# A change to a kernel

A Trainium2 kernel in raw Bass. Each change is traced through the code before it is run; then its result is given, and at the end why.

## The inputs

From the reference program:

~~~python
D_MODEL = 1024
BATCH = 1
SEQ = 256
DEPTH = 1
N_META = 16
CHUNK = 128
PAD_FRONT = CHUNK - N_META
D_MIX = D_MODEL
RET_HEADS = 4
RET_DK = D_MIX // 2 // RET_HEADS
RET_DV = D_MIX // 2 // RET_HEADS
MLSTM_HEADS = 4
MLSTM_DH = D_MIX // 2 // MLSTM_HEADS
CONV_K = 5
N_EXPERTS = 16
EC_CAPACITY = 2
D_FF = 128 * ((8 * D_MODEL // 3 + 127) // 128)
ROPE_BASE = 10000.0
EPS = 1e-6
NEG = -1e30
RET_QK = RET_HEADS * RET_DK
RET_V = RET_HEADS * RET_DV
ML_W = MLSTM_HEADS * MLSTM_DH
N_GATES = 4 * MLSTM_HEADS
PROJ_SIZES = (RET_QK, RET_QK, RET_V, RET_V, ML_W, ML_W, ML_W, ML_W, N_GATES)
PROJ_COLS = sum(PROJ_SIZES)
SPLIT_AT = tuple(int(s) for s in np.cumsum(PROJ_SIZES)[:-1])
DEPTH_2 = 2
N_EVEN = (DEPTH_2 + 1) // 2
N_ODD = DEPTH_2 // 2
NEG_INF = -1e30
Q_BLOCK = 128
FOX_WIDTH = D_MODEL // 2
FOX_HEAD_DIM = 64
FOX_HEADS = FOX_WIDTH // FOX_HEAD_DIM
SC_WIDTH = D_MODEL - FOX_WIDTH
SC_GROUPS = SC_WIDTH // 64
SC_K = 3
LRU_WIDTH = D_MODEL
LRU_BW = 256
RG_CONV_K = 4
def setup_inputs(seed=0):
    out = dict(first_inputs(seed))
    for name, value in second_inputs(seed + 1).items():
        if name != "x":
            out[name + "_2"] = value
    return out
def setup_inputs(seed=0):
    import zlib
    import numpy as np
    out = dict(_drawn_inputs(seed))
    spreads = {}
    factors = {'conv_b': 4.062,
     'g_mix_post_2': 2.719,
     'g_cross_pre_2': 3.533,
     'g_cross_post_2': 3.046,
     'g_ffn_pre_2': 2.792,
     'g_ffn_post_2': 4.259,
     'c_conv_b_2': 4.679,
     'c_b_a_2': 60.135,
     'c_b_i_2': 23.503}
    for name, (base, spread) in spreads.items():
        noise = np.random.default_rng([zlib.crc32(name.encode()), seed]).standard_normal(out[name].shape)
        drawn = base * np.exp(spread * noise) if base else spread * noise
        out[name] = jnp.asarray(drawn.astype(out[name].dtype))
    for name, factor in factors.items():
        out[name] = (out[name] * factor).astype(out[name].dtype)
    return out
~~~

## The kernel

This version passes the check below. Parts that the changes do not touch are left out, as marked.

~~~python
from contextlib import ExitStack
import numpy as np
import concourse.bass as bass
from concourse import mybir
P = 128
F32 = mybir.dt.float32
F32R = mybir.dt.float32r
U32 = mybir.dt.uint32
ALU = mybir.AluOpType
ACT = mybir.ActivationFunctionType
AX = mybir.AxisListType
D = 1024
# ... lines 13 to 16 left out
TT = (T + P - 1) // P
ROWS = [min(P, T - P * i) for i in range(TT)]
H = 4
EXP = 16
# ... lines 21 to 52 left out
def constants():
# ... lines 54 to 56 left out
    c["ident"] = np.eye(P, dtype=f)
# ... lines 58 to 62 left out
    half = 64
    inv = 10000.0 ** (-np.arange(half, dtype=f) / half)
# ... lines 65 to 91 left out
def build(nc, t, out, upto=99):
    with ExitStack() as ctx:
# ... lines 94 to 99 left out
        def S(name):
            if name not in sems:
                sems[name] = ctx.enter_context(nc.semaphore(name))
            return sems[name]
        bank = [ctx.enter_context(nc.psum_tensor(f"bank{i}", [P, 512], F32)) for i in range(8)]
        W = sb("weight_ring", SLOTS * SLOT)
        ident = sb("ident", P)
# ... lines 107 to 128 left out
        def tiles(ap, n):
            return ap.rearrange("p (t n) -> p t n", t=n)
# ... lines 131 to 181 left out
        aff = z(TT * EXP, 24896)
# ... lines 183 to 248 left out
                self.last[bank_no] = (taker, self.taken[taker])
                return len(self.entries) - 1
        pj = Projections()
        A_FIRST = [pj.add(k % 2, "act") for k in range(32)]
        A_OUT = [pj.add(k % 4, "dve") for k in range(8)]
        if True:
            C = {}
            for L in range(2):
                if L == 0:
                    for k in range(12):
                        C["ab", k] = pj.add(k % 4, "act")
                    for k in range(4):
                        C["mix_out", 0, k] = pj.add(k % 4, "act")
                else:
                    for k in range(5):
                        C["c_in", k] = pj.add(k % 4, "act")
                    for k in range(8):
                        C["c_gates", k] = pj.add(k % 4, "act")
                    for k in range(5, 8):
                        C["c_in", k] = pj.add(k % 4, "act")
                    for k in range(4):
                        C["mix_out", 1, k] = pj.add(k % 4, "act")
                for k in range(4):
                    C["xq", L, k] = pj.add(k % 4, "act")
                for k in range(4):
                    C["xo", L, k] = pj.add(k % 4, "act")
                for k in range(FT // 2):
                    C["gate", L, k] = pj.add((2 * k) % 4, "dve")
                    C["up", L, k] = pj.add((2 * k + 1) % 4, "dve")
                for k in range(4):
                    C["down", L, k] = pj.add(k, "act")
        chunk_used = []
        for name, c in C_CHUNKS:
            L = int(name[-1]) if name[-1].isdigit() else None
            if name == "ab":
                entry = C["ab", c]
            elif name in ("ab_out", "c_out"):
                entry = C["mix_out", 0 if name == "ab_out" else 1, c]
            elif name == "c_in":
                entry = C["c_in", (c + 4) % 8]
            elif name in ("c_a", "c_i"):
                entry = C["c_gates", 3 if name == "c_a" else 7]
            elif name[:-1] == "down" and c < FT // 2 - 1:
                chunk_used.append((S("ffn_down_used"), L * (FT // 2 - 1) + c + 1))
                continue
            elif name[:-1] == "down":
                entry = C["down", L, 3]
            else:
                entry = C[name[:-1], L, c]
            chunk_used.append((S("proj_ready"), entry + 1))
        c_index = {key: k for k, key in enumerate(C_CHUNKS)}
        def is_split(k):
            name, c = C_CHUNKS[k]
            if name == "c_in":
                return c in (5, 6, 7, 0)
            return {"ab": 1 <= c <= 5, "ab_out": True, "c_out": True, "xq": c > 0, "xo": True, "gate": c > 0,
                    "up": True, "down": True}.get(name.rstrip("01"), False)
        split_chunks = [k for k in range(len(C_CHUNKS)) if is_split(k)]
        split_index = {k: n for n, k in enumerate(split_chunks)}
        POOL_TILES = 5
        def raw_slot(k):
            return W[:, (k % CSLOTS) * SLOT:(k % CSLOTS + 1) * SLOT]
        highs = rounded("weights_high_ring", "weight_ring", CSLOTS * SLOT, PSLOTS * SLOT)
        lows = rounded("weights_low_ring", "weight_ring", (CSLOTS + PSLOTS) * SLOT, PSLOTS * SLOT)
        x_high = rounded("input_high", "weight_ring", (CSLOTS + 2 * PSLOTS) * SLOT, SLOT)
        x_low_ffn = rounded("input_low_ffn", "squares", 0, SLOT)
        x_low_pre = rounded("input_low_pre", "arena", 12288, SLOT)
        x_low_out = rounded("input_low_out", "arena", 14336, SLOT)
        def part(ring, n):
            return ring[:, (n % PSLOTS) * SLOT:(n % PSLOTS + 1) * SLOT]
        def chunk_landed(eng, key):
            k = c_index[key]
            s = k % CSLOTS
            eng.wait_ge(landed(s), 16 * (A_USES[s] + B_USES[s] + k // CSLOTS + 1))
            return s
        def taken_after(who, k):
            return sum(1 for e in pj.entries[:k + 1] if e[1] == who)
        def pe_bank_free(pe, k):
            before = pj.entries[k][2]
            if before:
# ... lines 329 to 334 stand in the diff
        def _(sp):
            x, meta = t["x"][0], t["meta_tokens"]
            xt = tiles(xtok, TT)
            sp.dma_start(xt[0:META, 0, :], meta).then_inc(S("x_landed"), 16)
            sp.dma_start(xt[META:P, 0, :], x[0:P - META, :]).then_inc(S("x_landed"), 16)
            sp.dma_start(xt[:, 1, :], x[P - META:2 * P - META, :]).then_inc(S("x_landed"), 16)
            sp.dma_start(xt[0:META, 2, :], x[2 * P - META:SEQ, :]).then_inc(S("x_landed"), 16)
            w_in = t["w_in"][0].rearrange("(t p) n -> p t n", p=P)
            w_out = t["w_out"][0].rearrange("(t p) n -> p t n", p=P)
            sp.dma_start(tiles(GW[:], KT), w_in[:, :, 4096:4112]).then_inc(S("gate_w_landed"), 16)
            for tile, group in enumerate(VEC_ROWS):
                for name, n in group:
                    at = VEC_AT[name][1]
                    src = t[name]
                    flat = src.rearrange(" ".join("abc"[:len(src.shape)]) + " -> (" + " ".join("abc"[:len(src.shape)]) + ")") \
                        if len(src.shape) > 1 else src
                    sp.dma_start(vrow[at:at + n, tile * P:(tile + 1) * P],
                                   flat.rearrange("(r f) -> r f", f=P)).then_inc(S("vec_landed"), 16)
            sp.wait_ge(S("vec_landed"), 16 * sum(len(g) for g in VEC_ROWS))
            for k, (name, c) in enumerate(A_CHUNKS):
                if k >= SLOTS:
                    sp.wait_ge(S("proj_ready"), 2 * (k - SLOTS + 1))
                src = w_in if name == "w_in" else w_out
                sp.dma_start(tiles(W[:, (k % SLOTS) * SLOT:(k % SLOTS + 1) * SLOT], KT),
                             src[:, :, 256 * c:256 * c + 256]).then_inc(landed(k % SLOTS), 16)
            sp.dma_start(tiles(RW[:], KT), t["w_router"][0].rearrange("(t p) n -> p t n", p=P))\
              .then_inc(S("router_w_landed"), 16)
            if upto < 2:
                return
            sp.wait_ge(S("gates_ready"), 2)
            sp.dma_start(tiles(GW[:, 0:64], KT), t["ab_w_in_2"][0].rearrange("(t p) n -> p t n", p=P)[:, :, 1536:1544])\
              .then_inc(S("fox_w_landed"), 16)
            def expert_slot(s):
                return W[:, s * DFF:(s + 1) * DFF]
            mem = t["mem_2"][0].rearrange("(i p) n -> p i n", p=P)
            def last_a_use(s):
                lo, hi = s * DFF // SLOT, ((s + 1) * DFF - 1) // SLOT
                return max(max(k for k in range(NA) if k % SLOTS == a) for a in range(lo, min(hi, SLOTS - 1) + 1)) + 1
            def gate_load(e, s):
                src = t["w_gate"][0][bass.ds(e, 1)].rearrange("a (t p) n -> t p (a n)", p=P)
                sp.dma_start(expert_slot(s), src[s]).then_inc(landed(s), 16)
            def up_load(e, s):
                src = t["w_up"][0][bass.ds(e, 1)].rearrange("a (t p) n -> t p (a n)", p=P)
                sp.dma_start(expert_slot(s), src[s]).then_inc(landed(s), 16)
            def down_load(e, s):
                src = t["w_down"][0][bass.ds(e, 1)].rearrange("a (p j) n -> p (a j n)", p=P)
                sp.dma_start(expert_slot(s), src[:, s * DFF:(s + 1) * DFF]).then_inc(landed(s), 16)
            def kv_load(e):
                L, c = e // 8, e % 8
                for half in range(2):
                    src = t["w_xkv_2"].rearrange("l (t p) (h c n) -> p l h c t n", p=P, h=2, n=P)
                    src = src[:, bass.ds(L, 1), half, bass.ds(c, 1)]
                    sp.dma_start(tiles(kvw[:], KT)[:, :, half * P:(half + 1) * P],
                                 src.rearrange("p l c t n -> p (l c t) n")).then_inc(S("kv_landed"), 16)
            def rest_of_expert(e):
                for s in range(ESLOTS):
                    sp.wait_ge(S("gate_used"), 8 * e + s + 1)
                    up_load(e, s)
                for s in range(ESLOTS):
                    sp.wait_ge(S("up_used"), 8 * e + s + 1)
                    down_load(e, s)
            for s in range(ESLOTS):
                sp.wait_ge(S("proj_ready"), 2 * last_a_use(s))
                gate_load(0, s)
            sp.wait_ge(S("proj_ready"), 2 * NA)
            sp.dma_start(tiles(memtok, 2), mem).then_inc(S("mem_landed"), 16)
            kv_load(0)
            rest_of_expert(0)
            with sp.Fori(1, EXP) as e:
                for s in range(ESLOTS):
                    sp.wait_ge(S("down_used"), 8 * e - 8 + s + 1)
                    gate_load(e, s)
                sp.wait_ge(S("kv_used"), e)
                kv_load(e)
                rest_of_expert(e)
            if upto < 3:
                return
            def chunk_source(name, c):
                col = slice(256 * c, 256 * c + 256)
                if name == "ab":
# ... lines 415 to 451 left out
        def _(pool):
# ... lines 453 to 464 left out
            for n in range(H * TT):
# ... lines 466 to 470 left out
                blk = dec[0:ROWS[i], h, i, P * i:P * i + ROWS[i]]
                pool.tensor_tensor(blk, blk, ident[0:ROWS[i], 0:ROWS[i]], ALU.add).then_inc(S("decay_ready"), 1)
# ... lines 473 to 501 left out
        def _(pe):
# ... lines 503 to 531 left out
            for i in range(KT):
                if i >= 4:
                    pe.wait_ge(S("xt_taken_act" if i % 2 == 0 else "xt_taken_dve"), i // 2 - 1)
                for j in range(TT):
                    last = pe.transpose(bank[i % 4][:, P * j:P * j + ROWS[j]], xt[0:ROWS[j], j, P * i:P * i + P],
                                        ident[0:ROWS[j], 0:ROWS[j]])
                last.then_inc(S("xt_ready"), 1)
            pe.wait_ge(S("vec_landed"), 16 * sum(len(g) for g in VEC_ROWS))
            for j, n in enumerate(VEC_COUNT):
                last = pe.transpose(bank[4][:, P * j:P * j + n], vrow[0:n, P * j:P * j + P], ident[0:n, 0:n])
# ... lines 542 to 565 left out
            def values_to_tokens(src, dst_bank):
                s3 = tiles(src, H)
                for j in range(TT):
                    for h in range(H):
                        last = pe.transpose(bank[dst_bank + j][0:ROWS[j], P * h:P * h + P],
                                            s3[:, h, P * j:P * j + ROWS[j]], ident[:])
# ... lines 572 to 588 left out
            for j in range(TT):
                last = pe.transpose(bank[3][0:ROWS[j], 8 * j:8 * j + 8], Bb[0:8, P * j:P * j + ROWS[j]], ident[0:8, 0:8])
# ... lines 591 to 593 left out
            def scores(q, k, gate, sem):
                pe.wait_ge(*gate)
                for j in range(TT):
                    last = pe.matmul(bank[4 + j][0:ROWS[j], 0:T], k[:, P * j:P * j + ROWS[j]], q, start=True, stop=True)
# ... lines 598 to 615 left out
            for n in range(8):
# ... lines 617 to 626 left out
                for j in order:
                    lo, hi = span(d, j)
                    pe.matmul(bank[2][:, lo:hi], mv3[0:ROWS[j], j, P * h:P * h + P], pt[0:ROWS[j], j, lo:hi],
                              start=(j == order[0]), stop=(j == order[-1]))
                for j in order:
                    lo, hi = span(d, j)
                    last = pe.matmul(bank[3][0:8, lo:hi], into[0:ROWS[j], 8 * r:8 * r + 8], pt[0:ROWS[j], j, lo:hi],
# ... lines 634 to 636 left out
                    scores(qk[:, h + 1, :], qk[:, H + h + 1, :], (S("m_probs"), n + 1), "m_scores")
            pe.wait_ge(S("recip_ready"), 1)
            for r in range(8):
                if r >= 2:
                    pe.wait_ge(S("recip_taken"), r - 1)
                else:
                    pe.wait_ge(S("num_taken"), 8)
                pe.matmul(bank[2 + r % 2][:, 0:T], pick[0:8, P * r:P * r + P], rowt[0:8, :], start=True, stop=True)\
                    .then_inc(S("recip_bcast"), 1)
            def head_mean(src, first_bank):
                s3 = tiles(src, H)
                for h in range(H):
                    last = pe.matmul(bank[first_bank + h][:, 0:T], ones[:], s3[:, h, :], start=True, stop=True)
                last.then_inc(S("hn_mean"), 1)
            def head_variance(sq, first_bank, n):
                sq3 = tiles(sq, H)
                pe.wait_ge(S("hn_squares"), n + 1)
                for h in range(H):
                    last = pe.matmul(bank[first_bank + h][:, 0:T], ones[:], sq3[:, h, :], start=True, stop=True)
                last.then_inc(S("hn_var"), 1)
            rq3, rk3, rv3 = tiles(rqT, H), tiles(rkT, H), tiles(rv, TT)
            pe.wait_ge(S("rot_out"), 8)
            pe.wait_ge(S("args_ready"), 8)
            for h in range(H):
                scores(rq3[:, h, :], rk3[:, h, :], (S("m_probs"), 8) if h == 0 else (S("r_probs"), h), "r_scores")
                if h == 0:
                    pe.wait_ge(S("hm_ready"), 1)
                    pe.wait_ge(S("proj_taken_act"), 32)
                    head_mean(HM, 0)
                if h == 2:
                    head_variance(hm_squares, 0, 0)
                pt = tiles(SQ[:, (h % 2) * 816:(h % 2 + 1) * 816], TT)
                pe.wait_ge(S("r_probs"), h + 1)
                if h:
                    pe.wait_ge(S("ret_taken"), h)
                for j in range(TT):
                    last = pe.matmul(bank[7][:, 0:T], rv3[0:ROWS[j], j, P * h:P * h + P], pt[0:ROWS[j], j, :],
                                     start=(j == 0), stop=(j == TT - 1))
                last.then_inc(S("ret_ready"), 1)
            pe.wait_ge(S("ret_taken"), H)
            head_mean(RET, 4)
            def out_part(n, first, end):
                k = 16 + n // 2
                if n % 2 == 0 and first == H:
                    chunk_a(k)
                if first == H:
                    pe_bank_free(pe, A_OUT[n])
                w = tiles(W[:, (k % SLOTS) * SLOT:(k % SLOTS + 1) * SLOT], KT)
                for i in range(first, end):
                    if n == 0 and i < H:
                        pe.wait_ge(S("y_ready"), 2 + i)
                    last = pe.matmul(bank[pj.entries[A_OUT[n]][0]][:, 0:T], w[:, i, P * (n % 2):P * (n % 2) + P], u3[:, i, :],
                                     start=(i == H), stop=(i == H - 1))
                if first == 0:
                    last.then_inc(S("proj_ready"), 1)
            pe.wait_ge(S("y_ready"), 1)
            for n in range(4):
                if n == 2:
                    head_variance(SQ[:, 0:H * T], 4, 1)
                out_part(n, H, KT)
            for n in range(KT):
                if n >= 4:
                    out_part(n, H, KT)
                out_part(n, 0, H)
                if n >= 3 and n % 2 == 1:
                    norm_part((n - 3) // 2, T)
            norm_part(3, T)
            if upto < 2:
                return
            pe.wait_ge(S("router_w_landed"), 16)
            rw = tiles(RW[:], KT)
            u23 = tiles(u2, KT)
            for i in range(KT):
                pe.wait_ge(S("norm_out"), 8 + i + 1)
                last = pe.matmul(bank[4][0:EXP, 0:T], rw[:, i, :], u23[:, i, :], start=(i == 0), stop=(i == KT - 1))
            last.then_inc(S("router_ready"), 1)
            pe.wait_ge(S("logits_taken"), 1)
            for j in range(TT):
                last = pe.transpose(bank[4][0:ROWS[j], 16 * j:16 * j + 16], logitsT[0:EXP, P * j:P * j + ROWS[j]], ident[0:EXP, 0:EXP])
            last.then_inc(S("router_ready"), 1)
# ... lines 717 to 723 stand in the diff
            pe.wait_ge(S("mem_landed"), 16)
            m3 = tiles(memtok, 2)
            for b in range(4):
                pe.wait_ge(S("utok_taken"), b + 1)
                for i in range(2):
                    for j in range(2):
# ... lines 730 to 741 stand in the diff
                last = pe.matmul(bank[5 + b][:, 0:272], ones[0:EXP, :], spread[0:EXP, 272 * b:272 * b + 272], start=True, stop=True)
            pe.transpose(bank[4][:, 0:EXP], idx2[0:EXP], ident[0:EXP, 0:EXP])
            pe.transpose(bank[4][:, EXP:2 * EXP], val2[0:EXP], ident[0:EXP, 0:EXP]).then_inc(S("choice_ready"), 1)
            ut3, ste3 = tiles(utok, TT), tiles(STe, TT)
            xs3 = tiles(xs, KT)
            mw3, kw3 = tiles(mwork, KT), tiles(kvw, KT)
            def gather():
                for i in range(KT):
                    for j in range(TT):
                        last = pe.matmul(bank[6][:, CAP * i:CAP * i + CAP], ut3[0:ROWS[j], j, P * i:P * i + P],
                                         ste3[0:ROWS[j], j, :], start=(j == 0), stop=(j == TT - 1))
                last.then_inc(S("xs_ready"), 1)
            def hidden(e, first_bank, sem, use):
                for s in range(ESLOTS):
                    if use == 2:
                        scatter(e, s)
                    pe.wait_ge(landed(s), 48 * e + 16 * (A_USES[s] + use))
                    w = W[:, s * DFF:(s + 1) * DFF].rearrange("p (f j) -> p f j", j=FT)
                    for c, (lo, hi) in enumerate(HCHUNKS):
                        for half in range(2):
                            last = pe.matmul(bank[first_bank + c][MPAD * half:MPAD * half + MPAD, 0:(hi - lo) * HF],
                                             xs3[:, s, :], w[:, lo:hi, HF * half:HF * half + HF],
                                             start=(s == 0), stop=(s == ESLOTS - 1), skip_group_check=True)
                    last.then_inc(S(sem), 1)
            def scatter(e, i):
                if i == 0:
                    pe.wait_ge(S("y_taken"), e + 1)
                    pe.wait_ge(S("se_ready"), e + 1)
                    pe.wait_ge(S("kv_taken"), e + 1)
                else:
                    pe.wait_ge(S("scatter_taken"), 8 * e + i)
                r, c = MPAD * (i // 4), P * (i % 4)
                pe.matmul(bank[7][:, 0:T], ys[r:r + MPAD, c:c + P], Se[r:r + MPAD, :], start=True, stop=True)\
                    .then_inc(S("scatter_ready"), 1)
            pe.wait_ge(S("xs_pads"), 1)
            pe.wait_ge(S("gather_ready"), TT)
            pe.wait_ge(S("ste_ready"), 1)
            gather()
            hid3 = th.rearrange("p (f j) -> p f j", j=HF)
            with pe.Fori(0, EXP) as e:
                pe.wait_ge(S("xs_taken"), e + 1)
                hidden(e, 0, "gate_used", 1)
                hidden(e, 3, "up_used", 2)
                pe.wait_ge(S("scatter_taken"), 8 * e + 8)
                pe.wait_ge(S("kv_landed"), 32 * e + 32)
                pe.wait_ge(S("mwork_ready"), e + 1)
                for i in range(KT):
                    pe.matmul(bank[7][:, 0:256], kw3[:, i, 0:P], mw3[:, i, :], start=(i == 0), stop=(i == KT - 1))
                for m in range(2):
                    for i in range(KT):
                        last = pe.matmul(bank[7][:, 256 + P * m:256 + P * m + P], mw3[:, i, P * m:P * m + P], kw3[:, i, P:2 * P],
                                         start=(i == 0), stop=(i == KT - 1))
                last.then_inc(S("kv_used"), 1)
                pe.wait_ge(S("ste_ready"), e + 2)
                gather()
                pe.wait_ge(S("hid_ready"), 3 * e + 3)
                for j in range(HF):
                    last = pe.transpose(bank[j // 4][:, P * (j % 4):P * (j % 4) + P], hid3[:, :, j], ident[:])
                    if j % 4 == 3 or j == HF - 1:
                        last.then_inc(S("hidT_ready"), 1)
                pe.wait_ge(S("xs_taken"), e + 2)
                slots = 0
                for j in range(FT):
                    if j < HF and j % 4 == 0:
                        pe.wait_ge(S("hidT_taken"), 3 * e + j // 4 + 1)
                    while slots <= DOWN_SLOT[j]:
                        pe.wait_ge(landed(slots), 48 * e + 16 * (A_USES[slots] + 3))
                        slots += 1
                    at = P * (j % HF) + MPAD * (j // HF)
                    for half in range(2):
                        last = pe.matmul(bank[6][MPAD * half:MPAD * half + MPAD, :], hidT[:, at:at + MPAD],
                                         W[:, j * D + 512 * half:j * D + 512 * half + 512],
                                         start=(j == 0), stop=(j == FT - 1), skip_group_check=True)
                    if j + 1 in DOWN_END:
                        last.then_inc(S("down_used"), 1)
            for i in range(KT):
                scatter(EXP, i)
            if upto < 3:
                return
            pe.wait_ge(S("scatter_taken"), 8 * (EXP + 1))
# ... lines 822 to 827 left out
            def pair(key, entry, moving, fresh=False, halves=(0, 1)):
# ... lines 829 to 831 left out
                for half in halves:
                    last = column_tile(entry, s, P * half, moving, 256, at=256 * half, wait=False, done=False,
                                       fresh=outs[0] - 8 if fresh and half == 0 else None)
# ... lines 835 to 846 left out
            def transpose_probs(n, src):
# ... lines 848 to 850 left out
                for qi in range(2):
                    for m in range(2):
                        last = pe.transpose(bank[7][:, 256 * m + P * qi:256 * m + P * qi + P],
                                            src[:, 256 * qi + P * m:256 * qi + P * m + P], ident[:])
# ... lines 855 to 869 left out
            def pair3(key, entry, x_low):
# ... lines 871 to 873 left out
                for half in range(2):
                    c = slice(P * half, P * half + P)
                    last = three_passes(bank[pj.entries[entry][0]][:, 256 * half:256 * half + 256],
# ... lines 877 to 883 left out
            for L in range(2):
# ... lines 885 to 937 left out
                else:
# ... lines 939 to 944 left out
                    for k in range(8):
# ... lines 946 to 951 left out
                        for half in range(2):
                            for i in range(2):
                                last = pe.matmul(bank[k % 4][:, 256 * half:256 * half + 256], w[:, 2 * b + i, P * half:P * half + P],
# ... lines 955 to 1024 left out
            for n in range(4):
                j, half = n // 2, n % 2
                for i in range(4):
                    last = pe.transpose(bank[n][:, P * i:P * i + P], x3[:, 4 * half + i, P * j:P * j + P], ident[:])
                last.then_inc(S("out_ready"), 1)
        @block.scalar
        def _(act):
# ... lines 1032 to 1057 left out
            act.dma_start(ident[:], t["ident"]).then_inc(S("ident_landed"), 16)
# ... lines 1059 to 1066 left out
            for i in range(0, KT, 2):
                act.wait_ge(S("xt_ready"), i + 1)
                act.activation(ht3[:, i, :], bank[i % 4][:, 0:T], ACT.Copy).then_inc(S("xt_taken_act"), 1)
# ... lines 1070 to 1095 left out
            def take(k, dst, func=ACT.Copy, scale=1.0, src=None):
# ... lines 1097 to 1100 left out
            def values(dst, first, count):
                d3 = tiles(dst, TT)
                for j in range(TT):
                    act.wait_ge(S("values_ready"), count + j + 1)
                    act.activation(d3[0:ROWS[j], j, :], bank[4 + j][0:ROWS[j], :], ACT.Copy).then_inc(S("values_taken"), 1)
            act.wait_ge(S("pads_ready"), 2)
            mv_T, mo_T, rq_T, rk_T, rv_T, rg_T = (tiles(x, H) for x in (mvT, moT, rqT, rkT, rvT, rgT))
            for k in range(12):
                if k < 8:
                    take(k, qkp[:, k, PAD:PAD + T])
                else:
                    take(k, mv_T[:, k - 8, :])
                decay(k)
                if 2 <= k < 10:
                    act.wait_ge(S("conv_ready"), k - 1)
                    act.activation(sq8[:, k - 2, :], qk[:, k - 2, :], ACT.Tanh, scale=0.5).then_inc(S("conv_tanh"), 1)
            act.wait_ge(S("xt_ready"), KT)
            values(mv, 4, 0)
            for k in range(12, 24):
                dst = (rq_T, rk_T, rv_T)[(k - 12) // 4][:, k % 4, :]
                take(k, dst, scale=float(P) ** -0.5 if k < 16 else 1.0)
            values(rv, 4, TT)
            act.wait_ge(S("stab_ready"), 1)
            act.activation(Mr[0:8], Mr[0:8], ACT.Exp, scale=-1.0).then_inc(S("floor_ready"), 1)
            act.wait_ge(S("decay_ready"), H * TT)
            num3 = tiles(NUM, 8)
            def unit_exps(n):
                h, d = n // 2, n % 2
                pt = tiles(SQ[:, (n % 2) * 816:(n % 2 + 1) * 816], TT)
                act.wait_ge(S("args_ready"), n + 1)
                for j in range(TT):
                    lo, hi = (P * j, T) if d == 0 else (0, min(T, P * (j + 1)))
                    last = act.activation(pt[0:ROWS[j], j, lo:hi], pt[0:ROWS[j], j, lo:hi], ACT.Exp, scale=-1.0)
                last.then_inc(S("unit_exps"), 1)
            unit_exps(0)
            for n in range(8):
                h, d = n // 2, n % 2
                if n < 7:
                    unit_exps(n + 1)
                k = 24 + n
                if k < 28:
                    take(k, mo_T[:, k - 24, :], ACT.Tanh, 0.5)
                else:
                    take(k, rg_T[:, k - 28, :])
                act.wait_ge(S("num_ready"), n + 1)
                act.activation(num3[:, 4 * d + h, :], bank[2][:, 0:T], ACT.Copy).then_inc(S("num_taken"), 1)
            act.wait_ge(S("proj_taken_act"), 32)
            act.activation(QK[:, 0:H * T], rgT, ACT.Tanh, scale=0.5).then_inc(S("rg_tanh"), 1)
            log_exp_set()
            def hn_squares(src, sq, n):
                act.wait_ge(S("hn_centred"), n + 1)
                act.activation(sq, src, ACT.Square).then_inc(S("hn_squares"), 1)
            def hn_rstd(dst, first_bank, n):
                act.wait_ge(S("hn_var"), n + 1)
                ln = tiles(dst, H)
                for h in range(H):
                    last = act.activation(ln[:, h, :], bank[first_bank + h][:, 0:T], ACT.Ln, bias=eps, scale=1.0 / P)
                after(last)
                act.activation(dst, dst, ACT.Exp, scale=-0.5).then_inc(S("hn_rstd"), 1)
            ret3 = tiles(RET, H)
            for h in range(H):
                if h == 1:
                    hn_squares(HM, hm_squares, 0)
                if h == 3:
                    hn_rstd(hm_rstd, 0, 0)
                act.wait_ge(S("ret_ready"), h + 1)
                act.activation(ret3[:, h, :], bank[7][:, 0:T], ACT.Copy).then_inc(S("ret_taken"), 1)
            hn_squares(RET, SQ[:, 0:H * T], 1)
            hn_rstd(ret_rstd, 4, 1)
            if upto < 2:
                return
            squares(ht3, T, ("proj_taken_dve", 0))
            rstd(T)
            a3 = tiles(aff, TT)
            act.wait_ge(S("router_max"), 2)
            for j in range(TT):
                last = act.activation(a3[0:ROWS[j], j, :], bank[4][0:ROWS[j], 16 * j:16 * j + 16], ACT.Exp,
                                      bias=smax[0:ROWS[j], j:j + 1], accum_out=ssum[0:ROWS[j], j:j + 1])
                last.then_inc(S("router_exps"), 1)
            ut3 = tiles(utok, TT)
# ... lines 1181 to 1187 stand in the diff
                act.activation(mT[:, 512 * b:512 * b + 512], bank[b][:], ACT.Copy).then_inc(S("mem_taken"), 1)
            act.wait_ge(S("mem_taken"), 4)
            act.wait_ge(S("norm_out"), 16)
            squares(tiles(mT, KT), 256)
            rstd(256)
            act.wait_ge(S("norm_sum"), 3)
            act.memzero(ys).then_inc(S("y_taken"), 1)
            act.memzero(small[0:8, 176:177]).then_inc(S("kv_taken"), 1)
            def take_xs(count):
                act.wait_ge(S("xs_ready"), count)
                act.activation(tiles(xs, KT)[:, :, 0:CAP], tiles(bank[6][:, 0:KT * CAP], KT), ACT.Copy).then_inc(S("xs_taken"), 1)
            take_xs(1)
            with act.Fori(0, EXP) as e:
                act.wait_ge(S("gate_used"), 8 * e + 8)
                for c, (lo, hi) in enumerate(HCHUNKS):
                    act.activation(th[:, HF * lo:HF * hi], bank[c][:, 0:HF * (hi - lo)], ACT.Tanh, scale=0.5)\
                       .then_inc(S("gate_tanh"), 1)
                act.wait_ge(S("kv_used"), e + 1)
                act.activation(kT2[:, bass.ds(256 * e, 256)], bank[7][:, 0:256], ACT.Copy)
                act.activation(v2[:, bass.ds(256 * e, 256)], bank[7][:, 256:512], ACT.Copy).then_inc(S("kv_taken"), 1)
                take_xs(e + 2)
                for b in range(3):
                    act.wait_ge(S("hidT_ready"), 3 * e + b + 1)
                    n = min(4, HF - 4 * b) * P
                    act.activation(hidT[:, 512 * b:512 * b + n], bank[b][:, 0:n], ACT.Copy).then_inc(S("hidT_taken"), 1)
                act.wait_ge(S("down_used"), 8 * e + 8)
                act.activation(ys, bank[6][:], ACT.Copy).then_inc(S("y_taken"), 1)
            if upto < 3:
                return
            x3, hn3, y3 = tiles(xT, KT), tiles(hN, KT), tiles(yT, KT)
            log_exp_set()
            act.wait_ge(S("scatter_ready"), 8 * (EXP + 1))
            squares(ht3[:, :, META:T], 256, ("scatter_taken", 8 * EXP))
            rstd(256)
            outs = [8 * 5]
            def pre_norm():
                squares(x3, 256, ("norm_out", outs[0] - 8))
                rstd(256)
                outs[0] += 8
            def post_norm(entries):
                for n, k in enumerate(entries):
                    proj_ready(act, k)
                    b = bank[pj.entries[k][0]]
                    squares_pair(n, tiles(b[:], 2), 256)
                    act.activation(hN[:, 512 * n:512 * n + 512], b[:], ACT.Copy).then_inc(S("proj_taken_act"), 1)
                rstd(256)
                outs[0] += 8
            def att_softmax(n, buf, scale, from_bank):
                act.wait_ge(S("att_max"), n + 1)
                for qi in range(2):
                    src = (bank[4 + n % 2] if from_bank else buf)[:, 256 * qi:256 * qi + 256]
                    last = act.activation(buf[:, 256 * qi:256 * qi + 256], src, ACT.Exp,
                                          bias=smax[:, 2 * (n % 2) + qi:2 * (n % 2) + qi + 1], scale=scale,
                                          accum_out=ssum[:, 2 * (n % 2) + qi:2 * (n % 2) + qi + 1])
                    last.then_inc(S("att_exps"), 1)
            def take_probs(n, dst):
                act.wait_ge(S("pt_ready"), n + 1)
                act.activation(dst, bank[7][:], ACT.Copy).then_inc(S("pt_taken"), 1)
            for L in range(2):
                pre_norm()
                if L == 0:
                    act.wait_ge(S("magnitudes"), 4)
                    after(act.activation(frow2[0:8], frow2[0:8], ACT.Exp, scale=-1.0))
                    act.activation(frow2[0:8], frow2[0:8], ACT.Ln, bias=1.0).then_inc(S("log_terms"), 1)
                    for k in range(6):
                        dst = (fq, fk, fv)[k // 2]
                        take(C["ab", k], dst[:, 512 * (k % 2):512 * (k % 2) + 512], src=lambda b: b[:])
                    att_softmax(0, fox_e[0], 1.0, False)
                    for n in range(8):
                        if n < 7:
                            att_softmax(n + 1, fox_e[(n + 1) % 2], 1.0, False)
                        take_probs(n, fox_pt[n % 2])
                        if n < 6:
                            dst = (fb, fc, fu)[n // 2]
                            take(C["ab", 6 + n], dst[:, 512 * (n % 2):512 * (n % 2) + 512], src=lambda b: b[:])
                        if n % 2 == 1:
                            act.wait_ge(S("att_out"), n + 1)
                            ins = act.activation(y3[:, n // 2, :], bank[4][:, 0:256], ACT.Copy)
                            ins.then_inc(S("att_out_taken"), 1)
                    act.wait_ge(S("att_out_taken"), 4)
                else:
# ... lines 1269 to 1273 left out
                    def gelu_in(k):
# ... lines 1275 to 1278 left out
                        act.activation(lgate[:, 512 * k:512 * k + 512], b[:], ACT.Copy).then_inc(S("proj_taken_act"), 1)
# ... lines 1280 to 1317 left out
                for n in range(n0, n0 + 4):
# ... lines 1319 to 1322 left out
                    act.activation(xo[:, 512 * (n % 4):512 * (n % 4) + 512], bank[6][:], ACT.Copy).then_inc(S("att_out_taken"), 1)
# ... lines 1324 to 1334 left out
            for n in range(4):
                j, half = n // 2, n % 2
                act.wait_ge(S("out_ready"), n + 1)
                act.activation(tiles(yT, 2)[:, j, 512 * half:512 * half + 512], bank[n][:], ACT.Copy).then_inc(S("out_rows"), 1)
        @block.vector
        def _(dve):
# ... lines 1341 to 1424 left out
            def unit_args(n):
# ... lines 1426 to 1431 left out
                for j in range(TT):
                    if d == 0:
                        lo, hi = P * j, T
                        bar = bar_fwd[0:ROWS[j], 0:T - P * j]
                    else:
                        lo, hi = 0, min(T, P * (j + 1))
                        bar = bar_bwd[0:ROWS[j], 256 - P * j:256 - P * j + hi]
                    last = dve.scalar_tensor_tensor(out=pt[0:ROWS[j], j, lo:hi], in0=bank[7][0:ROWS[j], lo:hi],
                                                    scalar=acol[0:ROWS[j], 8 * j + r:8 * j + r + 1], in1=bar,
                                                    op0=ALU.subtract, op1=ALU.max)
                last.then_inc(S("args_ready"), 1)
            def unit_probs(n):
# ... lines 1444 to 1447 left out
                for j in range(TT):
                    lo, hi = (P * j, T) if d == 0 else (0, min(T, P * (j + 1)))
                    v = pt[0:ROWS[j], j, lo:hi]
                    last = dve.scalar_tensor_tensor(out=v, in0=v, scalar=MLSTM_C, in1=bank[4 + j][0:ROWS[j], lo:hi],
# ... lines 1452 to 1464 left out
            for j in range(TT):
                last = dve.tensor_copy(acol[0:ROWS[j], 8 * j:8 * j + 8], bank[3][0:ROWS[j], 8 * j:8 * j + 8])
# ... lines 1467 to 1506 left out
            for h in range(H):
# ... lines 1508 to 1511 left out
                for j in range(TT):
                    last = dve.tensor_tensor(pt[0:ROWS[j], j, :], dec[0:ROWS[j], h, j, :], bank[4 + j][0:ROWS[j], 0:T], ALU.mult)
# ... lines 1514 to 1544 left out
            dve.tensor_reduce(smax[0:ROWS[2], 2:3], b3[0:ROWS[2], 2:3, :], AX.X, ALU.max, negate=True).then_inc(S("router_max"), 1)
            dve.wait_ge(S("router_exps"), TT)
            dve.reciprocal(ssum[:, 0:2], ssum[:, 0:2])
            after(dve.reciprocal(ssum[0:ROWS[2], 2:3], ssum[0:ROWS[2], 2:3]))
            a3 = tiles(aff, TT)
            for j in range(TT):
                last = dve.tensor_scalar(a3[0:ROWS[j], j, :], a3[0:ROWS[j], j, :], ssum[0:ROWS[j], j:j + 1], None, ALU.mult)
            last.then_inc(S("aff_ready"), 1)
            dve.wait_ge(S("affT_ready"), 1)
# ... lines 1554 to 1841 left out
~~~

## The check

Each version is built for the chip and then run in the instruction-level simulator with its race detector on. The run must end, and the outputs must be finite and agree with the reference within bounds. A version can fail by a data race, a semaphore race, a deadlock, NaN or inf, wrong values, a read of memory that it has not written, or a refusal by the build. The simulator fills memory that was never written with NaN and refuses most reads of bytes that still belong to an earlier tile. The race detector takes semaphore waits and drains, with what follows from them, as order. Queue order serves between TensorE's matmuls and transposes, except in the row-tile case below; on another engine it does not order a compute instruction's write after an earlier compute instruction's read, whatever the distance. It also counts as data races, when nothing orders them, two engines on one PSUM bank and 32-partition quadrant, reads included; two matmuls from different row tiles of one tiling mode into one bank and quadrant; and two Pool instructions in which different Q7 cores both read or both write the same 16 partitions, the cores being counted from each operand's start partition. A wait on an engine's compute instruction covers its earlier compute instructions. Most reads of SBUF or PSUM bytes last written under another tensor's name are refused, padding included.

## Change 1, to the kernel above

~~~diff
--- before.py
+++ after.py
@@ -329,6 +329,7 @@
                 pe.wait_ge(S(f"proj_taken_{before[0]}"), before[1])
         def proj_ready(eng, k):
             eng.wait_ge(S("proj_ready"), k + 1)
+        UTOK_BANKS = [0, 1, 2, 3, 6, 4]
         MLSTM_C = 0.25 * float(P) ** -0.5
         block = ctx.enter_context(nc.Block())
         @block.sync
@@ -717,7 +718,13 @@
             pe.wait_ge(S("proj_taken_dve"), KT)
             for n in range(2 * TT):
                 j, half = n // 2, n % 2
-                b = [0, 1, 2, 3, 5, 6][n]
+                b = UTOK_BANKS[n]
+                if n == 3:
+                    pe.wait_ge(S("aff_ready"), 1)
+                    a3 = tiles(aff, TT)
+                    for m in range(TT):
+                        last = pe.transpose(bank[5][0:EXP, P * m:P * m + ROWS[m]], a3[0:ROWS[m], m, :], ident[0:ROWS[m], 0:ROWS[m]])
+                    last.then_inc(S("affT_ready"), 1)
                 for i in range(4):
                     last = pe.transpose(bank[b][0:ROWS[j], P * i:P * i + P], u23[:, 4 * half + i, P * j:P * j + ROWS[j]], ident[:])
                 last.then_inc(S("utok_ready"), 1)
@@ -730,12 +737,7 @@
                         last = pe.transpose(bank[b][:, 256 * i + P * j:256 * i + P * j + P],
                                             m3[:, j, P * (2 * b + i):P * (2 * b + i) + P], ident[:])
                 last.then_inc(S("mem_ready"), 1)
-            pe.wait_ge(S("aff_ready"), 1)
             pe.wait_ge(S("utok_taken"), 6)
-            a3 = tiles(aff, TT)
-            for j in range(TT):
-                last = pe.transpose(bank[5][0:EXP, P * j:P * j + ROWS[j]], a3[0:ROWS[j], j, :], ident[0:ROWS[j], 0:ROWS[j]])
-            last.then_inc(S("affT_ready"), 1)
             norm_sum(256)
             pe.wait_ge(S("spread_ready"), 1)
             for b in range(2):
@@ -1181,7 +1183,7 @@
             for n in range(2 * TT):
                 j, half = n // 2, n % 2
                 act.wait_ge(S("utok_ready"), n + 1)
-                act.activation(ut3[0:ROWS[j], j, 512 * half:512 * half + 512], bank[[0, 1, 2, 3, 5, 6][n]][0:ROWS[j], :], ACT.Copy)\
+                act.activation(ut3[0:ROWS[j], j, 512 * half:512 * half + 512], bank[UTOK_BANKS[n]][0:ROWS[j], :], ACT.Copy)\
                    .then_inc(S("utok_taken"), 1)
             for b in range(4):
                 act.wait_ge(S("mem_ready"), b + 1)
~~~

### Trace

1. The hunks in order.
 - Hunk 1 adds the list `UTOK_BANKS = [0, 1, 2, 3, 6, 4]` before the block, so that two engine functions can read it.
 - Hunk 2, on TensorE: the token transposes of `u23` take their bank from that list. At `n == 3` there is a new wait on `aff_ready`, three transposes of `aff` into bank 5, and an increment of `affT_ready`.
 - Hunk 3, on TensorE: the old `aff_ready` wait and the old `aff` transposes, which stood after the memory transposes, go away. `utok_taken` >= 6 stays, followed by `norm_sum(256)`.
 - Hunk 4, on ScalarE: the copies into `utok` read from `UTOK_BANKS[n]`.

2. Shapes. T = 16 + 256 = 272, TT = 3, ROWS = [128, 128, 16]. The loop runs n = 0..5.
 - n = 0: j = 0, half = 0, bank 0, 128 rows.
 - n = 3: j = 1, half = 1, bank 3, 128 rows.
 - n = 4: j = 2, half = 0, bank 6 (was 5), 16 rows.
 - n = 5: j = 2, half = 1, bank 4 (was 6), 16 rows.
 Four transposes of 128 columns fill 512 fp32, one bank exactly. ScalarE uses the same list and index, so producer and consumer agree.

3. Does the build see the names? `UTOK_BANKS` is defined in `build` before `nc.Block()` and is read by both inner functions. In the PE function `a3` is assigned before its use in the same `if`. The inner loop variable is `m`, so `j`, `half`, `n` and `b` survive. `last` is given its `affT_ready` increment and is then reassigned by the four `u23` transposes before `utok_ready`. Both increments land on the intended instruction.

4. Are the moved transposes legal? Input `a3[0:ROWS[m], m, :]` has 128, 128 or 16 partitions and 16 columns. Output `bank[5][0:EXP, P * m:P * m + ROWS[m]]` has 16 partitions and columns 0:128, 128:256 and 256:272. The identity is cut to ROWS[m]. These are the operands of the removed block, in SBUF on the input side and PSUM on the output side.

5. Who writes `aff` before the read? ScalarE writes it with `ACT.Exp` and increments `router_exps`; VectorE waits for TT, scales each tile in place and puts `aff_ready` on the last scaling. The new PE wait is on `aff_ready` >= 1, so all three tiles are written, with only the valid rows read.

6. Can the new wait at n = 3 close a cycle? `aff_ready` needs `router_exps` = 3. ScalarE issues those exps before its first `utok` copy, behind `router_max` >= 2. VectorE's visible `router_max` reduction works on the logits that PE transposed before `router_ready`, earlier than this loop. ScalarE's copies need `utok_ready` 1, which PE gives at n = 0, but nothing before the exps needs it. VectorE's next printed wait after `aff_ready` is `affT_ready`, which PE now gives without any `utok_taken`. No cycle appears; the dependency became shorter.

7. Bank 4 is the riskiest new destination: the token logits lie there. Are their readers done when n = 5 writes partitions 0:16 of bank 4?
 - ScalarE's three exps read `bank[4][0:ROWS[j], ...]`; `router_exps` counts them, and VectorE waits for all three before it makes `aff_ready`.
 - VectorE's maximum reduction stands earlier on VectorE than the instruction with `aff_ready`, and a wait on an engine's compute instruction covers its earlier compute instructions.
 - PE meets `aff_ready` at n = 3, before n = 5.
 The placement of the wait closes both the data hazard and the bank conflict. The Trainium skill's PSUM page asks for guarding by bank and quadrant, and this wait gives that.

8. After n = 5, who next writes bank 4? The next printed writes are `pe.transpose(bank[4][:, 0:EXP], idx2...)` and the `val2` one. They follow `utok_taken` >= 6, which includes the copy of n = 5. If the hidden `norm_sum` uses bank 4, it also follows that wait.

9. Bank 6 at n = 4. The old loop wrote the same 16 rows of bank 6 at n = 5, one trip later, with no extra wait between. The new trip also has `aff_ready` ahead of it. Its reader is the ScalarE copy; later writers, the spread matmul at b = 1 and `gather()`, come after `utok_taken` >= 6. Closed.

10. Bank 5. The prior readers of the head variance in banks 4 to 7 are ScalarE's `Ln` activations. They precede, on ScalarE's queue, the router exps, and `aff_ready` follows those exps, so a completion chain covers them. The affinities then stay in bank 5 while VectorE works. The remaining PE writes before `spread_ready` go to banks 3, 6, 4, then 0..3 for memory. `norm_sum` already ran after the affinity transposes without a printed wait for VectorE's read. Its bank is left out, but its order relative to bank 5's contents is unchanged. Bank 5 is next rewritten by `bank[5 + b]` at b = 0, behind `spread_ready`. Leaving n = 4 there would have collided with VectorE's read of the affinities, and the list moves it away, so ScalarE no longer reads bank 5 in this loop.

11. Memory transposes: b = 0..3 wait for `utok_taken` >= b + 1, and banks 0..3 still belong to n = 0..3. For b = 0 bank 0 is taken after one copy; for b = 3 bank 3 after four. The list keeps its first four entries, so these counts still match.

12. The removed block carried order with it. Formerly `affT_ready` told VectorE that all token transposes, all memory transposes and six `utok` copies were complete. Now it tells only that n = 0..2 and the `aff` transposes are complete. Does VectorE after `dve.wait_ge(S("affT_ready"), 1)` write over `u2`, `memtok`, or something ScalarE still reads or writes? The VectorE lines from 1554 and much of the buffer layout are left out, so an alias in the arena cannot be tested. Nothing printed names such an alias: the later results are `spread`, `idx2`, `val2`, `Se` and `STe`, and their readers wait on their own semaphores. This remains the one open place.

13. Do readers of `utok` lose an order? `gather()` is on PE, which itself waits for `utok_taken` >= 6 before `norm_sum(256)`. Closed by that retained line. `norm_sum(256)` on PE still follows the memory transposes, while ScalarE's `squares` needs `mem_taken` and `norm_out` 16; no affinity wait was needed there.

14. Semaphore totals: `affT_ready` still rises once, `utok_ready` six times, `utok_taken` six times. Each has one incrementing engine, so no new pair of increments can meet a wait.

15. Weighing. Banks, counts, operands and progress all agree. The riskiest printed access is the n = 5 write into bank 4, closed by `pe.wait_ge(S("aff_ready"), 1)` at n = 3. The residual risk is a data race through a hidden buffer alias with VectorE's earlier start. The forecast is a pass.

Verdict before the run: it passes the check (chance of passing: 77 in 100).

### Result

The version passed the check.

## Why change 1 passed

A near version read memory that it had not written, or went out of bounds:

~~~text
RuntimeError: Attempt to read data for psum tensor bank3 (id: 4) accessed memory that's partially uninitialized
~~~

From that version to this one:

~~~diff
--- before.py
+++ after.py
@@ -723,6 +723,6 @@
                     pe.wait_ge(S("aff_ready"), 1)
                     a3 = tiles(aff, TT)
-                    for j in range(TT):
-                        last = pe.transpose(bank[5][0:EXP, P * j:P * j + ROWS[j]], a3[0:ROWS[j], j, :], ident[0:ROWS[j], 0:ROWS[j]])
+                    for m in range(TT):
+                        last = pe.transpose(bank[5][0:EXP, P * m:P * m + ROWS[m]], a3[0:ROWS[m], m, :], ident[0:ROWS[m], 0:ROWS[m]])
                     last.then_inc(S("affT_ready"), 1)
                 for i in range(4):
~~~

The easiest place to break was the transposes of `aff` placed inside the `n` loop. Python loop variables are not scoped, and the `u23` transposes that follow still use `j`. The changed code uses `for m in range(TT):`, so at `n == 3` `j` is still 1 and `bank[b][0:ROWS[j], ...]` writes 128 rows of bank 3. ScalarE then reads `bank[UTOK_BANKS[n]][0:ROWS[j], :]` with its own `j = 1`, also 128 rows.

The near version wrote `for j in range(TT):`. That leaves `j = 2`, so PE wrote only `ROWS[2]` = 16 rows of bank 3 by 512 columns, and from token tile 2. ScalarE still read 128 rows by 512 columns. Its message names `bank3` as "partially uninitialized", which is `UTOK_BANKS[3]`; the message does not name the reader, which is likely that ScalarE copy. The rule, reads only of written bytes, comes from the check and the message.

The other risk, bank 4 at `n = 5`, is held by `pe.wait_ge(S("aff_ready"), 1)` at `n == 3`: VectorE gives it only after the readers of the logits.

On a chip. No chip run of this version is shown, and a pass in the simulator leaves that open.

The trace in hindsight. The forecast was right. Step 3 decided it: "The inner loop variable is `m`, so `j`, `half`, `n` and `b` survive" names exactly what the near version lost, though step 15 ranked bank 4 as riskier. Step 7 closes bank 4 by printed lines. Step 12 rested on left-out VectorE lines and the left-out layout; the result settles that open doubt for the simulator only: no race from VectorE's earlier start was reported. Steps 8 and 10 left the bank of `norm_sum` open for the same reason, and the pass shows no conflict there.

To carry over. When a block with its own Python loop is moved inside another loop, check that its loop variable does not overwrite one that later lines of the trip still use. When a bank is reused, check that the wait placed before it covers the old readers.
